# HGRN2 heads: schedule of the meta-token output turn and gating, the level-5 score blend, and one rotary follow-up step

A Trainium2 kernel in raw Bass, reviewed for correctness before it was run.

## The reference

~~~python
import math
import jax
import jax.numpy as jnp
from jax import lax
import numpy as np
D_MODEL = 1024
BATCH = 1
SEQ = 512
DEPTH = 2
N_META = 16
HG_HEADS = 8
HG_KDIM = 128
HG_VDIM = 128
HG_WIDTH = HG_HEADS * HG_VDIM
HG_QK_WIDTH = HG_HEADS * HG_KDIM
CHUNK = 16
AT_HEADS = 8
AT_HEAD_DIM = 64
AT_WIDTH = AT_HEADS * 2 * AT_HEAD_DIM
MIX_WIDTH = HG_WIDTH + AT_WIDTH
Q_BLOCK = 128
ROPE_THETA = 10000.0
NORM_EPS = 1e-6
F_FLOOR = 1e-30
IN_COLS = (HG_QK_WIDTH, HG_QK_WIDTH, HG_QK_WIDTH, HG_WIDTH, HG_WIDTH,
           AT_WIDTH, AT_WIDTH, AT_WIDTH, AT_WIDTH)
IN_WIDTH = 9216
kernel_name = "hymba_hgrn2_diffattn_encoder"
def rmsnorm(x, g):
    xf = x.astype(jnp.float32)
    ms = jnp.mean(xf * xf, axis=-1, keepdims=True)
    return xf * lax.rsqrt(ms + NORM_EPS) * g.astype(jnp.float32)
def rope_tables(L):
    inv = ROPE_THETA ** (-jnp.arange(0, AT_HEAD_DIM, 2, dtype=jnp.float32) / AT_HEAD_DIM)
    ang = jnp.arange(L, dtype=jnp.float32)[:, None] * inv[None, :]
    return jnp.cos(ang), jnp.sin(ang)
def apply_rope(t, cos, sin):
    tf = t.astype(jnp.float32)
    half = AT_HEAD_DIM // 2
    t1, t2 = tf[..., :half], tf[..., half:]
    c = cos[None, :, None, None, :]
    s = sin[None, :, None, None, :]
    return jnp.concatenate([t1 * c - t2 * s, t2 * c + t1 * s], axis=-1)
def hgrn2_chunk_scan(q, k, v, log_f):
    Bs, L, H, K = q.shape
    V = v.shape[-1]
    N = L // CHUNK
    q, k, log_f = (t.reshape(Bs, N, CHUNK, H, K) for t in (q, k, log_f))
    v = v.reshape(Bs, N, CHUNK, H, V)
    b = jnp.cumsum(log_f, axis=2)
    b_last = b[:, :, -1:]
    mask = jnp.tril(jnp.ones((CHUNK, CHUNK), dtype=bool))[:, :, None, None]
    diff = b[:, :, :, None] - b[:, :, None, :]
    dec = jnp.where(mask, jnp.exp(jnp.where(mask, diff, 0.0)), 0.0)
    att = jnp.einsum('bnthk,bnshk,bntshk->bnhts', q, k, dec)
    o_intra = jnp.einsum('bnhts,bnshv->bnthv', att, v)
    q_dec = q * jnp.exp(b)
    k_dec = k * jnp.exp(b_last - b)
    decay = jnp.exp(b_last[:, :, 0])
    def step(S, xs):
        qd, kd, vn, dn = xs
        o = jnp.einsum('bthk,bhkv->bthv', qd, S)
        S = dn[..., None] * S + jnp.einsum('bthk,bthv->bhkv', kd, vn)
        return S, o
    xs = (jnp.moveaxis(q_dec, 1, 0), jnp.moveaxis(k_dec, 1, 0),
          jnp.moveaxis(v, 1, 0), jnp.moveaxis(decay, 1, 0))
    S0 = jnp.zeros((Bs, H, K, V), jnp.float32)
    _, o_inter = lax.scan(step, S0, xs)
    o = o_intra + jnp.moveaxis(o_inter, 0, 1)
    return o.reshape(Bs, L, H, V)
def hgrn2_mixer(q, fz_fwd, fz_bwd, i_v, gate, lb, norm_gain):
    Bs, L = q.shape[:2]
    qh = q.reshape(Bs, L, HG_HEADS, HG_KDIM).astype(jnp.float32)
    vh = i_v.reshape(Bs, L, HG_HEADS, HG_VDIM).astype(jnp.float32)
    def gates(z, lb_dir):
        z = z.reshape(Bs, L, HG_HEADS, HG_KDIM).astype(jnp.float32)
        lb_dir = lb_dir.reshape(HG_HEADS, HG_KDIM)
        f = lb_dir + (1.0 - lb_dir) * jax.nn.sigmoid(z)
        k_in = (1.0 - lb_dir) * jax.nn.sigmoid(-z)
        log_f = jnp.log(jnp.maximum(f, F_FLOOR))
        return k_in, log_f
    k_f, a_f = gates(fz_fwd, lb[0])
    k_b, a_b = gates(fz_bwd, lb[1])
    flip = lambda t: jnp.flip(t, axis=1)
    o = hgrn2_chunk_scan(qh, k_f, vh, a_f) + \
        flip(hgrn2_chunk_scan(flip(qh), flip(k_b), flip(vh), flip(a_b)))
    g = gate.reshape(Bs, L, HG_HEADS, HG_VDIM).astype(jnp.float32)
    o = rmsnorm(o, norm_gain) * jax.nn.silu(g)
    return o.reshape(Bs, L, HG_WIDTH)
def diff_attention_mixer(q, k, v, gate, lam_vecs, subln_g, layer_idx, cos, sin):
    Bs, L = q.shape[:2]
    qh = apply_rope(q.reshape(Bs, L, AT_HEADS, 2, AT_HEAD_DIM), cos, sin)
    kh = apply_rope(k.reshape(Bs, L, AT_HEADS, 2, AT_HEAD_DIM), cos, sin)
    vh = v.reshape(Bs, L, AT_HEADS, 2 * AT_HEAD_DIM).astype(jnp.float32)
    lam_init = 0.8 - 0.6 * math.exp(-0.3 * layer_idx)
    lv = lam_vecs.astype(jnp.float32)
    lam = jnp.exp(jnp.sum(lv[0] * lv[1])) - jnp.exp(jnp.sum(lv[2] * lv[3])) + lam_init
    nb = -(-L // Q_BLOCK)
    pad = nb * Q_BLOCK - L
    qp = jnp.pad(qh, ((0, 0), (0, pad), (0, 0), (0, 0), (0, 0)))
    qb = qp.reshape(Bs, nb, Q_BLOCK, AT_HEADS, 2, AT_HEAD_DIM).transpose(1, 0, 2, 3, 4, 5)
    scale = AT_HEAD_DIM ** -0.5
    def block(qblk):
        s = jnp.einsum('bqhcd,bkhcd->bhcqk', qblk, kh) * scale
        p = jax.nn.softmax(s, axis=-1)
        p_diff = p[:, :, 0] - lam * p[:, :, 1]
        return jnp.einsum('bhqk,bkhv->bqhv', p_diff, vh)
    o = lax.map(block, qb)
    o = o.transpose(1, 0, 2, 3, 4).reshape(Bs, nb * Q_BLOCK, AT_HEADS, 2 * AT_HEAD_DIM)[:, :L]
    g = gate.reshape(Bs, L, AT_HEADS, 2 * AT_HEAD_DIM).astype(jnp.float32)
    o = rmsnorm(o, subln_g) * (1.0 - lam_init) * jax.nn.silu(g)
    return o.reshape(Bs, L, AT_WIDTH)
def setup_inputs(seed: int = 0) -> dict:
    key = jax.random.key(seed)
    ks = jax.random.split(key, 10)
    f32 = jnp.float32
    return {
        "x": jax.random.normal(ks[0], (BATCH, SEQ, D_MODEL), f32),
        "meta_tokens": jax.random.normal(ks[1], (N_META, D_MODEL), f32),
        "norm_g": 1.0 + 0.02 * jax.random.normal(ks[2], (DEPTH, D_MODEL), f32),
        "w_in": jax.random.normal(ks[3], (DEPTH, D_MODEL, IN_WIDTH), f32) * D_MODEL ** -0.5,
        "hg_lb_logits": jax.random.normal(ks[4], (DEPTH, 2, HG_QK_WIDTH), f32),
        "hg_norm_g": 1.0 + 0.02 * jax.random.normal(ks[5], (DEPTH, HG_VDIM), f32),
        "diff_lambda": 0.1 * jax.random.normal(ks[6], (DEPTH, 4, AT_HEAD_DIM), f32),
        "diff_subln_g": 1.0 + 0.02 * jax.random.normal(ks[7], (DEPTH, 2 * AT_HEAD_DIM), f32),
        "w_out": jax.random.normal(ks[8], (DEPTH, MIX_WIDTH, D_MODEL), f32) * MIX_WIDTH ** -0.5,
        "final_norm_g": 1.0 + 0.02 * jax.random.normal(ks[9], (D_MODEL,), f32),
    }
def reference(x, meta_tokens, norm_g, w_in, hg_lb_logits, hg_norm_g, diff_lambda,
              diff_subln_g, w_out, final_norm_g):
    dtype = x.dtype
    Bs = x.shape[0]
    meta = jnp.broadcast_to(meta_tokens[None].astype(dtype), (Bs, N_META, D_MODEL))
    h = jnp.concatenate([meta, x], axis=1)
    L = h.shape[1]
    cos, sin = rope_tables(L)
    lbp = jax.nn.softmax(hg_lb_logits.astype(jnp.float32), axis=0)
    lbs = jnp.cumsum(lbp, axis=0) - lbp[0:1]
    split_idx = [int(s) for s in np.cumsum(IN_COLS)[:-1]]
    for l in range(DEPTH):
        u = rmsnorm(h, norm_g[l]).astype(dtype)
        p = u @ w_in[l]
        hq, hf_f, hf_b, hi, hgt, aq, ak, av, agt = jnp.split(p, split_idx, axis=-1)
        o_h = hgrn2_mixer(hq, hf_f, hf_b, hi, hgt, lbs[l], hg_norm_g[l])
        o_a = diff_attention_mixer(aq, ak, av, agt, diff_lambda[l], diff_subln_g[l], l, cos, sin)
        mixed = jnp.concatenate([o_h, o_a], axis=-1).astype(dtype)
        h = h + mixed @ w_out[l]
    out = rmsnorm(h, final_norm_g).astype(dtype)
    return out[:, N_META:]
_drawn_inputs = setup_inputs
def setup_inputs(seed=0):
    import zlib
    import numpy as np
    out = dict(_drawn_inputs(seed))
    spreads = {}
    factors = {'hg_norm_g': 4.737, 'diff_subln_g': 6.23, 'final_norm_g': 2.855}
    for name, (base, spread) in spreads.items():
        noise = np.random.default_rng([zlib.crc32(name.encode()), seed]).standard_normal(out[name].shape)
        drawn = base * np.exp(spread * noise) if base else spread * noise
        out[name] = jnp.asarray(drawn.astype(out[name].dtype))
    for name, factor in factors.items():
        out[name] = (out[name] * factor).astype(out[name].dtype)
    return out
~~~

## The kernel before

This version passed the check below.

Parts that the change does not touch are left out, as marked.

~~~python
import math
from contextlib import ExitStack
import concourse.bass as bass
import numpy as np
from concourse import mybir
P = 128
DEPTH = 2
D_MODEL = 1024
N_META = 16
SEQ = 512
T = N_META + SEQ
HALF = T // 2
HG_HEADS = 8
AT_HEADS = 8
AT_HEAD_DIM = 64
HEADS = HG_HEADS + AT_HEADS
KT = D_MODEL // P
IN_TILES = 9216 // P
OUT_TILES = D_MODEL // P
NORM_EPS = 1e-6
F_FLOOR = 1e-30
ROPE_THETA = 10000.0
N_CHUNKS = SEQ // P
HALF_CHUNK = P // 2
N_RAW = 2
N_CUT = 3
BLOCK = 32
N_BLOCKS = P // BLOCK
LEVELS = 8
META_LEVELS = 5
HG_TILES = ("zf", "zb", "q", "v", "g")
AT_TILES = ("aq", "ak", "av", "ag")
LAST = DEPTH - 1
SCALED = ("zf", "zb", "q", "v", "g", "av", "ag")
REAL_ONLY = ("zb", "q", "g", "aq", "ag", "outA", "outB", "outC")
STAGE_USE = {"zf": 0, "zb": 1, "g": 2, "aq": 0, "ak": 1, "ag": 2}
TOTALS_AT = {}
# ... lines 38 to 41 left out
TOTALS = _at
EARLY_TILES = 4
EARLY_K = KT - 1
def layer_units():
    units = []
    for c in range(HEADS):
        units += [(what, c, i, c - 1) for i, what in enumerate(HG_TILES if c < HG_HEADS else AT_TILES)]
        if c == HG_HEADS + 1:
            units += [("outA", c, j, c - 1) for j in range(OUT_TILES)]
    units += [("outB", HEADS, j, HEADS - 1) for j in range(EARLY_TILES)]
    units += [("outB", HEADS, j, HEADS) for j in range(EARLY_TILES, EARLY_TILES + 2)]
    units += [("outC", HEADS, 0, HEADS)]
    return units + [("outB", HEADS, j, HEADS) for j in range(EARLY_TILES + 2, OUT_TILES)]
UNITS = layer_units()
LAYER_UNITS = len(UNITS)
FIRST_UNIT = {c: next(i for i, u in enumerate(UNITS) if u[1] == c and u[0] != "outA") for c in range(HEADS)}
OUT_A_END = max(i for i, u in enumerate(UNITS) if u[0] == "outA") + 1
OUT_B = UNITS.index(("outB", HEADS, 0, HEADS - 1))
OUT_LATE = OUT_B + EARLY_TILES
OUT_C = OUT_LATE + 2
TILE_ORDER = (EARLY_TILES, EARLY_TILES + 1, *range(EARLY_TILES), *range(EARLY_TILES + 2, OUT_TILES))
CUT_AFTER = {OUT_C: range(EARLY_TILES + 2), OUT_C + 1: (EARLY_TILES + 2,), OUT_C + 2: (EARLY_TILES + 3,)}
THIRD_UNIT = 2
WARM_UP = 18
TURN_KEYS = LEVELS + 1
HG_STEPS = LEVELS + 5
KF, KB, QB, QF = range(4)
TURNS = LEVELS - 1
GROUP = 3
GROUPS = (LEVELS - 2) // GROUP
GROUP_STEPS = (5, 8)
FIRST_READ = 6
BLENDS = 5
META_AT = P
COPIES = LEVELS - 2
READY = LEVELS + 1
AT_STEPS = 2 * 6 + 1
HG_FEED = (2, 4, 5, 3, 3, 3, 3, 3, 3, 3, 3, 3, 2)
SHORT_FEED = (2, 4, 5, 3, 3, 3, 3, 3, 3, 2, 3, 3, 2)
AT_FEED = (3, 3, 3, 2, 2, 3, 2, 3, 2, 3, 2, 2, 2)
LAST_FEED = (3, 3, 3, 3, 2, 2, 2, 2, 2, 2, 2, 1, 1)
# ... lines 83 to 126 left out
def unit_of(tile):
    return next(i for i, u in enumerate(UNITS) if u[0] == "outB" and u[2] == tile)
def short(l, what):
    return l == LAST and what in REAL_ONLY
# ... lines 131 to 136 left out
TURNED_BY_PE = (HG_HEADS - 1, HEADS - 2, HEADS - 1)
# ... lines 138 to 153 left out
def gated_by(l, what, c):
    at = l * (3 * HG_HEADS + AT_HEADS)
    if what == "ag":
        return at + 3 * HG_HEADS + c - HG_HEADS + 1
    return at + 3 * c + STAGE_USE[what] + 1
# ... lines 159 to 167 left out
LANDED = landed()
# ... lines 169 to 171 left out
        while at in taken:
            at += 1
        steps[i] = at
        taken.add(at)
    return steps
RAISED = raised()
def late_by(c, s, steps):
    return [i for i in LANDED if LANDED[i] + steps.get(UNITS[i][0], steps["any"]) == HG_STEPS * c + s]
def units_taken(c, s):
    return late_by(c, s, {"av": 0 if c == HG_HEADS else 1, "any": 0})
def units_gated(c, s):
    return [i for i in late_by(c, s, {"any": 1}) if UNITS[i][0] in ("zf", "zb", "g", "ag")]
def units_raised(c, s):
    return [i for i in RAISED if RAISED[i] == HG_STEPS * c + s]
def units_cut(c, s):
    return [i for i in RAISED if RAISED[i] + 1 == HG_STEPS * c + s]
def units_followed(c, s):
    wide = c == HG_HEADS
    return late_by(c, s, {"ak": 2 if wide else 1, "ag": 2 if wide else 3, "outA": 0, "outB": 0, "any": 2})
def split_turn(c, i):
    return c == HG_HEADS or c > HG_HEADS + 1 and UNITS[i][0] == "ak"
def turns_finished(c, s):
    return [i for i in units_followed(c, s - 1) if UNITS[i][0] in ("aq", "ak") and split_turn(c + 1, i)]
def value_unit(c):
    return FIRST_UNIT[c] + (3 if c < HG_HEADS else 2)
def values_taken():
    return {c + 1: HG_STEPS * c + s for c in range(HEADS - 1) for s in range(HG_STEPS)
            if value_unit(c + 1) in units_taken(c, s)}
VALUES_TAKEN = values_taken()
LAYER_STEPS = HEADS * HG_STEPS + 2
def load_step(u):
    l, i = divmod(u - N_RAW - N_CUT, LAYER_UNITS)
    if i < len(HG_TILES):
        return l * LAYER_STEPS - 1
    if i in RAISED:
        return l * LAYER_STEPS + min(RAISED[i] + 1, HEADS * HG_STEPS)
    return l * LAYER_STEPS + HEADS * HG_STEPS
def encoder_trunk(nc, x_t, w_units, norm_g, lb_logits, hg_gain, lambdas, at_gain, final_g,
# ... lines 210 to 213 left out
    ALU = mybir.AluOpType
    ACT = mybir.ActivationFunctionType
    X = mybir.AxisListType.X
    ctx = ExitStack()
    with ctx:
        def sb(name, shape, dt=f32):
            return ctx.enter_context(nc.sbuf_tensor(name, shape, dt))
        def sem(name):
            return ctx.enter_context(nc.semaphore(name))
# ... lines 223 to 229 left out
        w_lo = sb("w_lo", [P, N_CUT, KT, P], f32r)
        masks = sb("masks", [P, LEVELS - 1, HALF_CHUNK], i32)
        ident = sb("ident", [P, P])
        ones = sb("ones", [P, P])
        cos_sin = sb("cos_sin", [P, 2, T])
# ... lines 235 to 256 left out
        k_low = sb("k_low", [P, 2, T], f32r)
        gates = sb("gates", [P, 2, T])
        k_levels = (qk_dec[:, 0, 0, :], qk_dec[:, 0, 1, :], decay[:, 2, :])
        q_levels = (q_level[:, 0, :], q_level[:, 1, :], decay[:, 3, :])
# ... lines 261 to 263 left out
        v_scratch = nc.dram_tensor("v_scratch", (P, N_BLOCKS, N_CHUNKS * BLOCK), f32, kind="Internal").ap()
        o_scratch = nc.dram_tensor("o_scratch", (P, N_BLOCKS, N_CHUNKS * BLOCK), f32, kind="Internal").ap()
# ... lines 266 to 273 left out
        score_meta = sb("score_meta", [P, P])
        o_rows = sb("o_rows", [P, N_CHUNKS + 1, P])
        o_sums = sb("o_sums", [P, N_CHUNKS + 1])
        o_inv = sb("o_inv", [P, N_CHUNKS + 1])
        rows_base = sb("rows_base", [P, N_CHUNKS])
        rows_rms = sb("rows_rms", [P, N_CHUNKS])
        minus_half = sb("minus_half", [P, N_CHUNKS + 1])
        mixed_t = sb("mixed_t", [P, T])
        sq = mixed_t
        rms_inv = sb("rms_inv", [P, T])
        eps_count = sb("eps_count", [P, 1])
# ... lines 285 to 288 left out
        proj = [ctx.enter_context(nc.psum_tensor(f"proj{i}", [P, 2, 512], f32)) for i in range(2)]
        pair = ctx.enter_context(nc.psum_tensor("pair", [P, 2, 512], f32))
        far = ctx.enter_context(nc.psum_tensor("far", [P, 2, 512], f32))
        main, meta = far[:, 0, :], far[:, 1, :]
        consts_in = sem("consts_in")
        masks_in = sem("masks_in")
# ... lines 295 to 467 left out
        def near_result():
            return meta[:, 2 * P:4 * P].rearrange("p (c n) -> p c n", c=N_CHUNKS)
        def meta_result(lv):
            if lv == META_LEVELS - 1:
                return pair[0:BLOCK, 0, 2 * P:2 * P + N_META]
            at = META_AT + lv * N_META
            return meta[0:BLOCK, at:at + N_META]
        def block_mask(lv):
            return masks[:, lv - 1, :].unsqueeze(1).to_broadcast([P, N_CHUNKS, HALF_CHUNK])
        def token_blocks(x, b):
            return x[:, N_META:T].rearrange("p (c b r) -> p c b r", c=N_CHUNKS, r=BLOCK)[:, :, b, :]
        def facing_totals(m, first):
            at = gate_f[:, :, 0:T] if m == 1 else totals[:, :, TOTALS_AT[m]:TOTALS]
            skip = 1 if m == N_META else 0
            n_pairs = (T if m < N_META else SEQ) // (2 * m)
            across = at.ap[1][0]
            start, stride = (skip + 1, across - 1) if first == KF else (across + skip + 1, -across - 1)
            return bass.AP(tensor=at.tensor, offset=at.offset + start,
                           ap=[at.ap[0], [stride, 2], [2, n_pairs], [0, m]])
        def o_landing(c):
            if c < HG_HEADS:
                return o_rows[:, 0:N_CHUNKS, :].rearrange("p c n -> p (c n)")
            return ops[:, 0, 0, 0:SEQ]
        def gain_of(l, c):
            return (g_hg if c < HG_HEADS else g_at)[:, l:l + 1]
        def v_main(j):
            return v_rows[:, :, j, :]
        block = ctx.enter_context(nc.Block())
        @block.sync
        def _(sp):
            def stack_other(a):
                sp.wait_ge(stack_lo, 4 * a + 2)
                for comp, rows in enumerate(comps):
                    sp.dma_start(q_stack[comps[1 - comp], comp, :].bitcast(f32), gate_f[rows, 2, :])\
                        .then_inc(stacked, 16)
                sp.wait_ge(stack_hi, 4 * (a + 1))
                for comp, rows in enumerate(comps):
                    sp.dma_start(k_stack[comps[1 - comp], comp, :].bitcast(f32),
                                 k_stack[rows, comp, :].bitcast(f32)).then_inc(stacked, 16)
            def load(u):
                if u == 1:
                    for k in range(1, KT):
                        sp.dma_start(h[:, k, :], x_t[:, k, :]).then_inc(x_in[k], 16)
                if u == N_RAW:
                    for dst, src in ((ident[:, :], identity), (lb[:, :, :], lb_logits), (g_hg[:, :], hg_gain),
                                     (g_at[:, :], at_gain), (g_final[:, :], final_g),
                                     (lam_in[:, :, :, :], lambdas)):
# ... lines 515 to 582 left out
        def _(pool):
# ... lines 584 to 589 left out
            pool.memset(cols[:, 7, :], 0.0).then_inc(pads_set, 1)
            pool.memset(o_rows[:, N_CHUNKS, :], 0.0).then_inc(pads_set, 1)
            pool.memset(k_low[:, :, :].bitcast(f32), 0.0).then_inc(pads_set, 1)
            pool.memset(parity[:, :, :], 0.0).then_inc(pads_set, 1)
# ... lines 594 to 602 left out
            def cut_mixed(n):
                pool.wait_ge(mix_hi_ready, n + 1)
                ts = tokens(n // HEADS, "outA")
                pool.tensor_tensor(mix_lo[:, n % 8, ts], mixed_t[:, ts],
                                   mix_hi[:, n % 8, ts].bitcast(f32), ALU.subtract)\
                    .then_inc(mix_lo_ready, 1)
# ... lines 609 to 621 left out
            def gate_rows(l, c):
# ... lines 623 to 628 left out
                ts = tokens(l, "g")
                pool.tensor_tensor(gates[:, c % 2, ts], stage[:, use % 2, 0, ts], stage[:, use % 2, 1, ts], ALU.mult)\
                    .then_inc(stage_read, 1)
            for l in range(DEPTH):
# ... lines 633 to 645 left out
        def _(act):
# ... lines 647 to 746 left out
            def copy_v(n):
                act.wait_ge(v_turned, n + 1)
                act.activation(v_meta[0:N_META, :], meta[0:N_META, 0:P], ACT.Copy).then_inc(v_ready, 1)
            def scale_output(n):
                act.wait_ge(o_inv_ready, n + 1)
# ... lines 752 to 798 left out
            def hgrn(l, c, s):
# ... lines 800 to 822 left out
                if s == HG_STEPS - 1:
                    if c > 0:
                        act.wait_ge(mixed, n)
                    elif n > 0:
                        act.wait_ge(main_turned, mains_turned(n))
                        act.wait_ge(meta_turned, metas_turned(n))
                    act.wait_ge(o_done, g + 1)
                    chunks = query_chunks(l)
# ... lines 831 to 853 left out
            def attend(l, c, s):
# ... lines 855 to 869 left out
                if comp == 0 and 2 <= i < 2 + chunks:
                    j = i - 2
                    rows = P if j < 4 else N_META
                    if j == 0:
                        if sent_round(c - 1):
                            act.wait_ge(o_blocked, rounds_before(n))
                        else:
                            act.wait_ge(main_turned, mains_turned(n))
                        act.wait_ge(meta_turned, metas_turned(n))
                    act.wait_ge(pv_done, chunks_before + j + 1)
                    inv = row_inv[0:rows, j % 2, 0:1]
# ... lines 881 to 901 left out
            def round_mixed(l, c):
# ... lines 903 to 906 left out
                ts = tokens(l, "outA")
                act.activation(mix_hi[:, c % 8, ts], mixed_t[:, ts], ACT.Copy).then_inc(mix_hi_ready, 1)
            act.wait_ge(ones_set, 4)
            act.wait_ge(pads_set, 6)
# ... lines 911 to 981 left out
        def _(dve):
# ... lines 983 to 1170 left out
            def finish_turn(l, i):
# ... lines 1172 to 1178 left out
                if c > HG_HEADS:
                    dve.wait_ge(stack_lo, 4 * (l * AT_HEADS + c - HG_HEADS))
                dve.tensor_tensor(gate_f[:, 0 if what == "aq" else 1, ts], a, b, ALU.add).then_inc(stage_read, 1)
            def stack_low(a, i):
                for comp, rows in enumerate(comps):
                    dve.wait_ge(stack_hi, 4 * a + 2 * i + comp + 1)
                    low = gate_f[rows, 2, :] if i == 0 else k_low[rows, comp, :]
                    dve.tensor_tensor(low, gate_f[rows, i, :],
                                      (q_stack, k_stack)[i][rows, comp, :].bitcast(f32),
                                      ALU.subtract).then_inc(stack_lo, 1)
            def blend_level(g, lv):
                dve.wait_ge(levels_done, g * GROUPS + group_of(lv) + 1)
                if g == 0:
# ... lines 1192 to 1234 left out
            def face_keys(g, c):
                dve.wait_ge(qk_ready, g * READY + 2)
                part, blocks, half, _ = halves_of(c, KF, 1, 0, T).ap
                keys, queries = halves_of(c, KF, 1, 0, T), halves_of(c, QB, 1, 0, T)
                keys = bass.AP(tensor=keys.tensor, offset=keys.offset, ap=[part, half, blocks])
                queries = bass.AP(tensor=queries.tensor, offset=queries.offset + half[0],
                                  ap=[part, [-half[0], 2], blocks])
                dve.tensor_tensor(next_dots(), keys, queries, ALU.mult).then_inc(dots_ready, 1)
            def widen_keys(g, c, lv):
                m = 2 ** (lv - 1)
# ... lines 1245 to 1252 left out
            def widen_queries(g, c, lv):
                m = 2 ** (lv - 1)
                dve.wait_ge(qk_ready, g * READY + lv + 1)
                if lv > 1:
                    dve.wait_ge(q_copied, g * COPIES + lv - 1)
                queries = moved_halves(c, QB, m)
                dve.tensor_tensor(queries, queries, facing_totals(m, QB), ALU.mult).then_inc(qk_ready, 1)
            def chain_back(l, g):
                dve.wait_ge(kv_done, 2 * g + 1)
# ... lines 1262 to 1283 left out
            def scale_output(n):
                dve.wait_ge(o_inv_ready, n + 1)
                rows = o_rows[:, 0:N_CHUNKS, :]
                ins = dve.tensor_tensor(rows, rows, o_inv[:, 0:N_CHUNKS].unsqueeze(2)
                                        .to_broadcast([P, N_CHUNKS, P]), ALU.mult)
                if n // HEADS < LAST:
                    step(ins)
                    rows = o_rows[0:N_META, N_CHUNKS, :]
                    ins = dve.tensor_scalar(rows, rows, o_inv[0:N_META, N_CHUNKS:N_CHUNKS + 1], None, ALU.mult)
                ins.then_inc(o_scaled, 1)
            def block_output(n):
                dve.wait_ge(o_scaled, n + 1)
                dve.wait_ge(v_written, 16 * N_BLOCKS * (n + 2))
                dve.transpose(blocks[:, :].rearrange("p (j h r) -> p h j r", j=N_BLOCKS, r=BLOCK),
                              o_rows[:, 0:N_CHUNKS, :].rearrange("p h (j c) -> p h j c", c=BLOCK))\
                    .then_inc(o_blocked, 1)
            def gate_main(l, c):
                n = l * HEADS + c
                dve.wait_ge(stage_read, 3 * n + 3)
                if n > 0:
                    dve.wait_ge(mix_lo_ready, n)
                out, by = mixed_t[:, N_META:T], gates[:, c % 2, N_META:T]
                if sent_round(c):
                    dve.wait_ge(o_landed, 16 * (rounds_before(n) + 1))
                    rows = o_landing(c + 1).rearrange("p (i h r) -> p h i r", i=N_BLOCKS, r=BLOCK)
                    out, by = (x.rearrange("p (h i r) -> p h i r", i=N_BLOCKS, r=BLOCK) for x in (out, by))
                else:
                    dve.wait_ge(main_turned, mains_turned(n) + 1)
                    rows = main[:, :]
                ins = dve.tensor_tensor(out, rows, by, ALU.mult)
                if l < LAST and not last_is_main(c):
                    step(ins)
                else:
                    ins.then_inc(mixed, 1)
            def gate_meta(l, c):
                if l == LAST:
                    return
                n = l * HEADS + c
                if last_is_main(c):
                    dve.wait_ge(stage_read, 3 * n + 3)
                    dve.wait_ge(mix_lo_ready, n)
                dve.wait_ge(meta_turned, metas_turned(n) + 1)
                dve.tensor_tensor(mixed_t[:, 0:N_META], meta[:, 0:N_META], gates[:, c % 2, 0:N_META], ALU.mult)\
                    .then_inc(meta_mixed if last_is_main(c) else mixed, 1)
            def hgrn(l, c, s):
                n, g = l * HEADS + c, l * HG_HEADS + c
                if s == 0:
                    if c > 0:
                        start_operands(l, c)
                    if c == 2:
                        scale_tables(l)
                elif s == 1:
                    face_keys(g, c)
                    widen_keys(g, c, 1)
                    total_pairs(1)
                elif s <= LEVELS:
                    lv = s - 1
                    if s == block_step(c) and c > 0:
                        block_output(n - 1)
                    widen_queries(g, c, lv)
                    if lv < TURNS:
                        widen_keys(g, c, lv + 1)
                    if lv < TURNS:
                        total_pairs(lv + 1)
                    if s == FIRST_READ:
                        blend_level(g, 3)
                        blend_near(g)
                    elif s == FIRST_READ + 1:
                        blend_level(g, 4)
                        if l < LAST:
                            copy_meta_levels(g)
                elif s == TURN_KEYS:
                    blend_level(g, 5)
                    if c > 0:
                        gate_main(l, c - 1)
                elif s == TURN_KEYS + 1:
                    chain_back(l, g)
                elif s == TURN_KEYS + 2:
                    chain_forward(g)
                    if c > 0:
                        gate_meta(l, c - 1)
            def row_max(a, i, comp):
                rows = P if i < 4 else N_META
                dve.wait_ge(s_done, 2 * before(a, 5, AT_HEADS) + 2 * i + comp + 1)
                dve.tensor_reduce(neg_max[0:rows, i % 2, comp:comp + 1], pair[0:rows, :, both],
                                  axis=mybir.AxisListType.XY, op=ALU.max, negate=True)\
                    .then_inc(max_ready, 1)
            def attend(l, c, s):
                a = l * AT_HEADS + c - HG_HEADS
                i, comp = s // 2, s % 2
                chunks, chunks_before = query_chunks(l), before(a, 5, AT_HEADS)
                if i < chunks:
                    row_max(a, i, comp)
                if s == 1:
                    scale_output(l * HEADS + c - 1)
                if s == block_step(c) and sent_round(c - 1):
                    block_output(l * HEADS + c - 1)
                if s == gate_step(c):
                    gate_main(l, c - 1)
                if s == 2:
                    gate_meta(l, c - 1)
                if comp == 0 and 1 <= i < 1 + chunks:
                    j = i - 1
# ... lines 1387 to 1411 left out
            for l in range(DEPTH):
# ... lines 1413 to 1417 left out
                    if l == i == 0:
                        evacuate(l, 1)
                        prepare_lower_bounds()
                    if i == 2:
                        start_operands(l, 0)
                block_values(l, 0)
                for c in range(HEADS):
                    for s in range(steps_of(c)):
                        ahead = [i for i in units_followed(c, s) if UNITS[i][0] in ("outA", "outB")]
                        for i in ahead:
                            follow(l, i)
                        if c == HG_HEADS:
                            cut_after(l, units_cut(c, s))
                        (hgrn if c < HG_HEADS else attend)(l, c, s)
                        if l == c == 0 and s == TURN_KEYS:
                            prepare_gains()
                        for i in turns_finished(c, s):
                            finish_turn(l, i)
                        for i in range(2):
                            if s == low_steps(l, c)[i] and HG_HEADS <= c + 1 < HEADS:
                                stack_low(l * AT_HEADS + c + 1 - HG_HEADS, i)
                        for i in units_taken(c, s):
                            evacuate(l, i)
                        if c + 1 < HEADS and HG_STEPS * c + s == VALUES_TAKEN[c + 1]:
                            block_values(l, c + 1)
                        for i in units_followed(c, s):
                            if i not in ahead:
                                follow(l, i)
                        if c != HG_HEADS:
                            cut_after(l, units_cut(c, s))
                scale_output(l * HEADS + HEADS - 1)
                for i in units_left(HEADS - 1):
                    follow(l, i)
                cut_after(l, units_cut(HEADS, 0))
                cut_after(l, units_cut(HEADS, 1))
                gate_main(l, HEADS - 1)
                gate_meta(l, HEADS - 1)
                for i in range(OUT_LATE, OUT_C):
                    follow(l, i)
# ... lines 1457 to 1479 left out
        def _(pe):
            def piece(l, i, k):
                what, c, j, _ = UNITS[i]
                t = l * LAYER_UNITS + i
                if k == 0:
# ... lines 1485 to 1489 left out
                    elif t >= 2:
                        pe.wait_ge(evacuated[t % 2], evac_count(t - 2))
                    if what == "outA":
                        pe.wait_ge(mix_lo_ready, l * HEADS + HG_HEADS)
                if i == OUT_B or (i == OUT_LATE and k == EARLY_K):
# ... lines 1495 to 1497 left out
                if i == 0:
                    tile = tile_order(l)[k]
                    pe.wait_ge(u_lo_ready, l * KT + k + 1)
                hi, lo = (mix_hi, mix_lo) if what in ("outA", "outB") else (u_hi, u_lo)
                wh, wl = w_hi[:, t % N_CUT, tile, :], w_lo[:, t % N_CUT, tile, :]
                for w, x, p in ((wh, hi, 0), (wh, lo, 1), (wl, hi, 2)):
# ... lines 1504 to 1536 left out
            def warm_up():
                pe.wait_ge(ones_set, 1)
                for i in range(WARM_UP):
                    at = i % N_CHUNKS * P
                    bank = (main, meta, pair[:, 0, :], pair[:, 1, :])[i // N_CHUNKS % 4]
                    pe.matmul(bank[:, at:at + P], ones[:, :], ones[:, :], start=True, stop=True)
            def half_piece(b, k):
# ... lines 1544 to 1558 left out
            def sum_last(b):
# ... lines 1560 to 1562 left out
                for j in range(2 * b, 2 * b + 2):
                    ins = pe.matmul(meta[:, j:j + 1], decay[:, (KT - 1) % 4, chunk(j)], ones[:, 0:1],
                                    start=True, stop=True)
                ins.then_inc(last_summed, 1)
            def turn_rows(j, halves_now=(0, 1)):
                for half in halves_now:
# ... lines 1569 to 1578 left out
                    for tile in range(4 * half, 4 * half + 4):
                        at = (tile - 4 * half) * P
                        ins = pe.transpose(turned_out(j, half)[:, at:at + P],
                                           gained_out(tile)[:, j * P:(j + 1) * P], ident[:, :])
                    ins.then_inc(out_turned, 1)
            def turn_v(l, c):
# ... lines 1585 to 1588 left out
                if l * HEADS + c > 0:
                    pe.wait_ge(o_taken, l * HEADS + c)
                pe.transpose(meta[0:N_META, 0:P], v_t[:, 0:N_META], ident[:, :]).then_inc(v_turned, 1)
            def near_level(l, g):
                if g == 0:
# ... lines 1594 to 1604 left out
            def level(l, g, lv):
                pe.wait_ge(k_copied, g * COPIES + lv - 1)
                pe.wait_ge(q_copied, g * COPIES + lv - 1)
                keys, queries = level_keys(lv), level_queries(lv)
                if lv < META_LEVELS and l < LAST:
                    pe.matmul(meta_result(lv), keys[:, 0:BLOCK], queries[:, 0:N_META], start=True, stop=True)
                for j in range(N_CHUNKS):
                    for b in range(N_BLOCKS):
                        at = N_META + j * P + b * BLOCK
                        if lv == LEVELS - 1:
                            facing, wide, to = N_META + j * P + (1 - b // 2) * HALF_CHUNK, HALF_CHUNK, 0
                        else:
                            other = b ^ 1 if lv == LEVELS - 2 else b
                            facing, wide, to = N_META + j * P + other * BLOCK, BLOCK, other % 2 * BLOCK
                        ins = pe.matmul(level_result(lv)[b * BLOCK:(b + 1) * BLOCK, j, to:to + wide],
                                        keys[:, at:at + BLOCK], queries[:, facing:facing + wide],
                                        start=True, stop=True)
                return ins
            def level_group(l, g, first):
                if first == 2:
                    near_level(l, g)
                for lv in range(first, first + GROUP):
                    ins = level(l, g, lv)
                ins.then_inc(levels_done, 1)
            def turn_main(n):
                if sent_round(n % HEADS):
                    return
                pe.wait_ge(o_scaled, n + 1)
                for j in range(N_CHUNKS):
                    ins = pe.transpose(main[:, j * P:(j + 1) * P], o_rows[:, j, :], ident[:, :])
                ins.then_inc(main_turned, 1)
            def turn_meta(n):
                if n // HEADS == LAST:
                    return
                pe.wait_ge(o_scaled, n + 1)
                pe.transpose(meta[:, 0:P], o_rows[:, N_CHUNKS, :], ident[:, :])\
                    .then_inc(meta_turned, 1)
            def hgrn(l, c, s):
                n, g = l * HEADS + c, l * HG_HEADS + c
                if 3 <= s <= LEVELS:
                    if s == 3:
                        if n > 0:
                            pe.wait_ge(o_taken, n)
                        if c > 0:
                            pe.wait_ge(states_ready, g)
                        if n > 0 and c == 0:
                            pe.wait_ge(mixed, n)
                    if s in GROUP_STEPS:
                        level_group(l, g, 2 + GROUP * GROUP_STEPS.index(s))
                elif s == TURN_KEYS:
                    pe.wait_ge(blended, g * BLENDS + 3)
                    if l < LAST:
                        pe.wait_ge(meta_read, g + 1)
                    turn_v(l, c)
                    pe.wait_ge(k_widened, (g + 1) * TURNS)
                    pe.wait_ge(blended, g * BLENDS + 4)
                    for j in range(first_back(l), N_CHUNKS):
                        ins = pe.transpose(pair[:, 0, j * P:(j + 1) * P], ops[:, c % 2, KB, chunk(j)],
                                           ident[:, :])
                    ins.then_inc(k_turned, 1)
                    if c > 0:
                        turn_main(n - 1)
                elif s == TURN_KEYS + 1:
                    pe.wait_ge(blended, (g + 1) * BLENDS)
                    pe.wait_ge(far_halves, 2 * (g + 1))
                    for j in range(N_CHUNKS - 1):
                        pe.transpose(pair[:, 1, j * P:(j + 1) * P], ops[:, c % 2, KF, chunk(j)], ident[:, :])
                    pe.wait_ge(v_ready, n + 1)
                    pe.transpose(meta[0:N_META, 0:P], ops[:, c % 2, KF, 0:N_META], ident[:, :])\
                        .then_inc(k_turned, 1)
                    pe.wait_ge(k_ready, 2 * g + 1)
                    pe.wait_ge(v_landed, 16 * (n + 1))
                    for j in range(first_back(l), N_CHUNKS):
                        ins = pe.matmul(pair[:, 0, j * P:(j + 1) * P], cols[:, j, :], v_main(j),
                                        start=True, stop=True)
                    ins.then_inc(kv_done, 1)
                elif s == TURN_KEYS + 2:
                    pe.wait_ge(k_ready, 2 * g + 2)
                    pe.matmul(pair[:, 1, 0:P], cols[:, 7, :], v_meta[:, :], start=True, stop=True)
                    for j in range(N_CHUNKS - 1):
                        ins = pe.matmul(pair[:, 1, (j + 1) * P:(j + 2) * P], cols[:, 4 + j, :],
                                        v_main(j), start=True, stop=True)
                    ins.then_inc(kv_done, 1)
                    if c > 0:
                        turn_meta(n - 1)
                elif s == HG_STEPS - 1:
                    pe.wait_ge(states_ready, g + 1)
                    pe.wait_ge(score_filled, g + 1)
                    if c > 0:
                        pe.wait_ge(mixed, n)
                    for j in range(N_CHUNKS):
                        out = main[:, j * P:(j + 1) * P]
                        pe.matmul(out, score[:, j, :], v_main(j), start=True, stop=False)
                        done = pe.matmul(out, ops[:, c % 2, QF, chunk(j)], state_f[:, j, :], start=False,
                                         stop=(j == 3))
                        if j < 3:
                            pe.matmul(out, ops[:, c % 2, QB, chunk(j)], state_b[:, j + 1, :],
                                      start=False, stop=True)
                        else:
                            ins = done
                    if l < LAST:
                        out = meta[:, 0:P]
                        pe.matmul(out, score_meta[:, :], v_meta[:, :], start=True, stop=False)
                        ins = pe.matmul(out, ops[:, c % 2, QB, 0:P], state_b[:, 0, :], start=False, stop=True)
                    ins.then_inc(o_done, 1)
            def attend(l, c, s):
# ... lines 1711 to 1731 left out
                if s == 2:
                    pe.wait_ge(v_ready, n + 1)
                    turn_main(n - 1)
                    turn_meta(n - 1)
                if comp == 0 and 2 <= i < 2 + chunks:
                    j = i - 2
# ... lines 1738 to 1740 left out
                    for kk in range(4):
                        pe.matmul(meta[:, 0:P], cols[:, kk, :], v_main(kk),
                                  start=(kk == 0), stop=False)
                    pe.matmul(meta[:, 0:P], cols[:, 4, :], v_meta[:, :],
                              start=False, stop=True).then_inc(pv_done, 1)
                if comp == 1 and 1 <= i < 1 + chunks:
# ... lines 1747 to 1757 left out
                    for kk in range(4):
                        pe.transpose(main[:, kk * P:kk * P + rows], p[:, chunk(kk)], ident[0:rows, 0:rows])
                    pe.transpose(meta[0:N_META, 0:rows], p[:, 0:N_META], ident[0:rows, 0:rows])\
                        .then_inc(p_turned, 1)
            for l in range(DEPTH):
# ... lines 1763 to 1776 left out
                turn_main(l * HEADS + HEADS - 1)
                turn_meta(l * HEADS + HEADS - 1)
                for k in range(EARLY_K - 2, EARLY_K):
                    piece(l, OUT_LATE, k)
# ... lines 1781 to 1804 left out
def packed_weights(w_in, w_out):
    units = np.empty((DEPTH * LAYER_UNITS, P, KT, P), w_in.dtype)
    turn = np.arange(P).reshape(2, 2, 32).transpose(0, 2, 1).reshape(P)
    group = {"q": 0, "zf": 1, "zb": 2, "v": 3, "g": 4, "aq": 5, "ak": 6, "av": 7, "ag": 8}
    for l in range(DEPTH):
        for i, (what, c, j, _) in enumerate(UNITS):
            if what == "outC":
                tile = w_out[l][-P:].reshape(P, KT, P).transpose(1, 0, 2).reshape(D_MODEL, P)
            elif what in ("outA", "outB"):
                rows = slice(0, D_MODEL) if what == "outA" else slice(D_MODEL, 2 * D_MODEL)
                tile = w_out[l][rows, j * P:(j + 1) * P]
            else:
                at = group[what] * D_MODEL + (c % HG_HEADS) * P
                tile = w_in[l][:, at:at + P]
                if what in ("aq", "ak"):
                    tile = tile[:, turn]
            units[l * LAYER_UNITS + i] = tile.reshape(KT, P, P).transpose(1, 0, 2)
    return units
def constants():
    s, t = np.meshgrid(np.arange(P), np.arange(P), indexing="ij")
    level = np.zeros((P, P), np.int64)
    for lv in range(1, LEVELS):
        level[(s ^ t) >= 2 ** (lv - 1)] = lv
    level = np.concatenate([level[i:i + HALF_CHUNK, i:i + HALF_CHUNK] for i in range(0, P, HALF_CHUNK)])
# ... lines 1829 to 1837 left out
def kernel(x, meta_tokens, norm_g, w_in, hg_lb_logits, hg_norm_g, diff_lambda, diff_subln_g,
# ... lines 1839 to 1862 left out
    args = [nc.dram_tensor(k, v.shape, mybir.dt.from_np(v.dtype), kind="ExternalInput").ap()
            for k, v in arrays.items()]
    out = nc.dram_tensor("out_t", (N_CHUNKS, P, 2, SEQ), mybir.dt.float32, kind="ExternalOutput").ap()
# ... lines 1866 to 1869 left out
~~~

## The change

The change shortens the tail of each HGRN2 head. The previous head's meta-token rows are now transposed and gated at step `TURN_KEYS`, right after the main gating, instead of two steps later among the state-chain work. The transpose lands in columns `2 * P:3 * P` of the `meta` bank, which the near-level scores have vacated, so it need not wait for the values and keys that pass through columns `0:P`. The level-5 blend moves to the end of step `LEVELS` so that the PE can reuse `pair` sooner, and the first attention head's query follow-up slides one step to even out the vector engine's load.

~~~diff
--- before.py
+++ after.py
@@ -186,9 +186,10 @@
 def units_cut(c, s):
     return [i for i in RAISED if RAISED[i] + 1 == HG_STEPS * c + s]
 def units_followed(c, s):
     wide = c == HG_HEADS
-    return late_by(c, s, {"ak": 2 if wide else 1, "ag": 2 if wide else 3, "outA": 0, "outB": 0, "any": 2})
+    queries = 3 if c == HG_HEADS - 1 else 2
+    return late_by(c, s, {"aq": queries, "ak": 2 if wide else 1, "ag": 2 if wide else 3, "outA": 0, "outB": 0, "any": 2})
 def split_turn(c, i):
     return c == HG_HEADS or c > HG_HEADS + 1 and UNITS[i][0] == "ak"
 def turns_finished(c, s):
     return [i for i in units_followed(c, s - 1) if UNITS[i][0] in ("aq", "ak") and split_turn(c + 1, i)]
@@ -487,8 +488,10 @@
         def o_landing(c):
             if c < HG_HEADS:
                 return o_rows[:, 0:N_CHUNKS, :].rearrange("p c n -> p (c n)")
             return ops[:, 0, 0, 0:SEQ]
+        def meta_turn():
+            return meta[:, 2 * P:3 * P]
         def gain_of(l, c):
             return (g_hg if c < HG_HEADS else g_at)[:, l:l + 1]
         def v_main(j):
             return v_rows[:, :, j, :]
@@ -1322,9 +1325,10 @@
                 if last_is_main(c):
                     dve.wait_ge(stage_read, 3 * n + 3)
                     dve.wait_ge(mix_lo_ready, n)
                 dve.wait_ge(meta_turned, metas_turned(n) + 1)
-                dve.tensor_tensor(mixed_t[:, 0:N_META], meta[:, 0:N_META], gates[:, c % 2, 0:N_META], ALU.mult)\
+                rows = (meta_turn() if c < HG_HEADS - 1 else meta)[:, 0:N_META]
+                dve.tensor_tensor(mixed_t[:, 0:N_META], rows, gates[:, c % 2, 0:N_META], ALU.mult)\
                     .then_inc(meta_mixed if last_is_main(c) else mixed, 1)
             def hgrn(l, c, s):
                 n, g = l * HEADS + c, l * HG_HEADS + c
                 if s == 0:
@@ -1352,17 +1356,15 @@
                         blend_level(g, 4)
                         if l < LAST:
                             copy_meta_levels(g)
                 elif s == TURN_KEYS:
-                    blend_level(g, 5)
                     if c > 0:
                         gate_main(l, c - 1)
+                        gate_meta(l, c - 1)
                 elif s == TURN_KEYS + 1:
                     chain_back(l, g)
                 elif s == TURN_KEYS + 2:
                     chain_forward(g)
-                    if c > 0:
-                        gate_meta(l, c - 1)
             def row_max(a, i, comp):
                 rows = P if i < 4 else N_META
                 dve.wait_ge(s_done, 2 * before(a, 5, AT_HEADS) + 2 * i + comp + 1)
                 dve.tensor_reduce(neg_max[0:rows, i % 2, comp:comp + 1], pair[0:rows, :, both],
@@ -1432,8 +1434,10 @@
                         if l == c == 0 and s == TURN_KEYS:
                             prepare_gains()
                         for i in turns_finished(c, s):
                             finish_turn(l, i)
+                        if c < HG_HEADS and s == LEVELS:
+                            blend_level(l * HG_HEADS + c, 5)
                         for i in range(2):
                             if s == low_steps(l, c)[i] and HG_HEADS <= c + 1 < HEADS:
                                 stack_low(l * AT_HEADS + c + 1 - HG_HEADS, i)
                         for i in units_taken(c, s):
@@ -1636,10 +1640,10 @@
             def turn_meta(n):
                 if n // HEADS == LAST:
                     return
                 pe.wait_ge(o_scaled, n + 1)
-                pe.transpose(meta[:, 0:P], o_rows[:, N_CHUNKS, :], ident[:, :])\
-                    .then_inc(meta_turned, 1)
+                out = meta_turn() if n % HEADS < HG_HEADS - 1 else meta[:, 0:P]
+                pe.transpose(out, o_rows[:, N_CHUNKS, :], ident[:, :]).then_inc(meta_turned, 1)
             def hgrn(l, c, s):
                 n, g = l * HEADS + c, l * HG_HEADS + c
                 if 3 <= s <= LEVELS:
                     if s == 3:
@@ -1663,8 +1667,9 @@
                                            ident[:, :])
                     ins.then_inc(k_turned, 1)
                     if c > 0:
                         turn_main(n - 1)
+                        turn_meta(n - 1)
                 elif s == TURN_KEYS + 1:
                     pe.wait_ge(blended, (g + 1) * BLENDS)
                     pe.wait_ge(far_halves, 2 * (g + 1))
                     for j in range(N_CHUNKS - 1):
@@ -1684,10 +1689,8 @@
                     for j in range(N_CHUNKS - 1):
                         ins = pe.matmul(pair[:, 1, (j + 1) * P:(j + 2) * P], cols[:, 4 + j, :],
                                         v_main(j), start=True, stop=True)
                     ins.then_inc(kv_done, 1)
-                    if c > 0:
-                        turn_meta(n - 1)
                 elif s == HG_STEPS - 1:
                     pe.wait_ge(states_ready, g + 1)
                     pe.wait_ge(score_filled, g + 1)
                     if c > 0:
~~~

## The check

The check is the build for the chip, then a run in the instruction-level simulator with its race detector on. The run must end, and the outputs must be finite and agree with the reference within bounds. The ways it can end:

A. it passes
B. a data race: two accesses to the same memory (SBUF, PSUM or DRAM) that nothing orders, a PSUM bank conflict among them
C. a semaphore race: a wait that different increments can meet, or an increment or clear that is not ordered with a wait and can change what the wait sees
D. deadlock or hang: instructions wait on each other for ever, whether the build finds the cycle, the simulator stops, or the run times out
E. NaN or inf turns up in an output or on the way
F. wrong values: finite, but they differ from the reference by more than the check allows
G. a read of memory that was never written or still holds another tile's data, or an access out of bounds
H. the build refuses the kernel: no space, an operand or instruction that the hardware rules do not allow, or a check of the builder such as low-precision accumulation
I. the chip stops the program with an error

## The review, before the run

**PSUM bank `far[:, 1]` (`meta`): the main risk.** Three things now share this 2 KiB bank around `TURN_KEYS`.
- Values: PE `turn_v` writes `meta[0:N_META, 0:P]`. ACT `copy_v` reads it after `v_turned` and raises `v_ready`.
- Meta rows: PE `turn_meta` writes `meta[:, 2 * P:3 * P]`. DVE `gate_meta` reads it and raises `mixed`.
- Keys: at `TURN_KEYS + 1` PE transposes KF into `meta[0:N_META, 0:P]`. The `k_ready` counts show that it is copied out.

Before the change, `turn_meta` ran at `TURN_KEYS + 2`, behind `pe.wait_ge(v_ready, n + 1)` and `pe.wait_ge(k_ready, 2 * g + 2)`. Every earlier reader of the bank had finished by then. `gate_meta` was closed by `pe.wait_ge(mixed, n)` before the next PE write there.

After the change, PE passes only these waits between `turn_v` and `turn_meta`: `k_widened`, `blended >= g * BLENDS + 4` and `o_scaled >= n`. None of them implies that `copy_v(n)` has read. The `v_ready` wait comes a step later. The PE write to partitions 0–127 and the ACT read of partitions 0–15 are therefore unordered in one bank and quadrant.

A second pair follows. `gate_meta` reads columns `2P:2P+16` while PE at `TURN_KEYS + 1` transposes KF into the same bank. PE waits there for `blended`, `far_halves` and `v_ready`. The last visible DVE signal among these is the level-5 blend, which now precedes `gate_meta` in DVE order. The `mixed` wait comes only at `HG_STEPS - 1`.

The bytes are disjoint in both pairs. The Trainium skill's PSUM page says that disjoint columns of one bank and quadrant still collide when two engines meet there.

The old code appears to follow that rule. It waits for `blended >= g * BLENDS + 3` and `meta_read` before `turn_v`, although the near and meta-level results lie at columns `P` and above. `meta_result` also sends level 4 to `pair`, although `meta` has free columns.

Heads c = 1..7 of layer 0 are exposed. In layer 1 `turn_meta` returns at once.

**Near scores against the new landing.** `blend_near` is DVE's second visible blend, and the base needed its read finished by the `blended + 3` wait. The bytes at `2P:3P` are free by then. The next head's near scores come after `mixed`. Safe.

**Both sides agree on the landing.** PE tests `n % HEADS < HG_HEADS - 1` and DVE tests `c < HG_HEADS - 1`. Head 7 and the attention heads stay at `0:P`. Safe.

**Semaphore counts.** `meta_turned` and `mixed` still get one increment per head in the same order. `gate_main` still precedes `gate_meta`, so its `stage_read` and `mix_lo_ready` waits still cover it. `blended` keeps its order. Safe.

**Deadlock over blend 5.** It waits for the PE group at s = 8. That group needs level-7 queries, which ACT copies at s = 7, once DVE has widened them there with `lv = 6`. With `HG_FEED` the cumulative pieces are 2, 6, 11, 14, 17, 20, 23, 26, 29, 32, 35, 38, 40. In heads 3 to 6 units end at steps 1, 2, 5, 8 and 10; at 8 PE runs the group before it feeds any piece, and the unit that starts there needs only the evacuation of the one that ended at 5. PE therefore does not need an evacuation queued behind the blend.

`gate_meta` at s = 9 needs only PE work whose DVE inputs precede it. No cycle found.

**The `aq` shift.** Only head 8's queries land during c = 7, early in the head. Landing plus three stays inside it, so the follow-up is neither lost nor doubled. `turns_finished` moves with it. `low_steps` is not shown, and a first `stack_low` before the new finish would hang. This is a small residual risk.

**Numerics and shapes.** The arithmetic is the same and the `[P, P]` transpose fits the bank. Safe.

**Least trust:** `turn_meta(n - 1)` at `TURN_KEYS`, ahead of the `v_ready` wait. If the detector compares only bytes, the version passes.

A 0.30, B 0.59, C 0.02, D 0.05, E 0.01, F 0.01, G 0.01, H 0.005, I 0.005
Forecast: B.

## The result

The version failed with a data race.

~~~text
PsumBankConflict: PSUM bank conflict (core 0): Activation READ(far) and the earlier PE WRITE(far) both use PSUM bank 7, partitions 0-31, and nothing orders them: the earlier instruction is PE instruction #924 and engine Activation is only synchronized with PE instructions through #919. Two engines may not access one 2048-byte PSUM bank within the same 32-partition quadrant at the same time, reads included and whether or not their bytes overlap (here partitions 0-127 on PE and 0-15 on Activation): the bank is one single-ported RAM per partition and the hardware does not arbitrate. On trn2 the NEFF runs to completion and NRT reports TRAINIUM_NC_ERROR_TYPE_PSUM_COLLISION (NRT_EXEC_COMPLETED_WITH_ERR, code 1004), a colliding read can return corrupted data and a colliding Activation or DVE write is mostly dropped; measured for every pairing of a PE write, an Activation read or write and a DVE read or write in one block, clean across quadrants and across banks. Order the two with a semaphore wait, or put them on different banks. (neuron-cc's scheduler fences such pairs, in a pass concourse does not run; Tile serializes the accesses to each PSUM bank.)
Prior Instruction I-9903 :  PE Matmult wait:S[o_scaled]>=1 out=[dt.float32@far_set+768:[[1024, 128], [1, 128]]] in=[dt.float32@ident_set:[[128, 128], [1, 128]], dt.float32@o_rows_set+512:[[640, 128], [1, 128]]] start_tensor_calc=True stop_tensor_calc=True is_transpose=True tile_size=(128, 128) tile_position=(0, 0)  update:S[meta_turned]++1
Current Instruction I-1683 : ACT Activation wait:S[v_turned]>=2 out=[dt.float32@v_meta_set:[[128, 16], [1, 128]]] in=[dt.float32@far_set+512:[[1024, 16], [1, 128]], 0, 1, 0] func=ActivationFunctionType.Copy  update:S[v_ready]++1
~~~

## The repair

A later version passed the same check. Against the failing version:

~~~diff
--- before.py
+++ after.py
@@ -484,19 +484,19 @@
             across = at.ap[1][0]
             start, stride = (skip + 1, across - 1) if first == KF else (across + skip + 1, -across - 1)
             return bass.AP(tensor=at.tensor, offset=at.offset + start,
                            ap=[at.ap[0], [stride, 2], [2, n_pairs], [0, m]])
         def o_landing(c):
             if c < HG_HEADS:
                 return o_rows[:, 0:N_CHUNKS, :].rearrange("p c n -> p (c n)")
             return ops[:, 0, 0, 0:SEQ]
         def meta_turn():
-            return meta[:, 2 * P:3 * P]
+            return main[:, 0:P]
         def gain_of(l, c):
             return (g_hg if c < HG_HEADS else g_at)[:, l:l + 1]
         def v_main(j):
             return v_rows[:, :, j, :]
         block = ctx.enter_context(nc.Block())
         @block.sync
         def _(sp):
             def stack_other(a):
                 sp.wait_ge(stack_lo, 4 * a + 2)
~~~

## Why

**The fault.** The change puts `turn_meta(n - 1)` directly after `turn_main(n - 1)` at `TURN_KEYS`, and lands it in `return meta[:, 2 * P:3 * P]`. `meta` is `far[:, 1, :]`, one PSUM bank. In the same step PE has just run `turn_v`, which transposes the value rows into `meta[0:N_META, 0:P]`. ACT reads those in `copy_v` and only then raises `v_ready`. PE's wait `pe.wait_ge(v_ready, n + 1)` stands one step later, at `TURN_KEYS + 1`.

Between the two PE writes the shown waits are on `k_widened`, `blended` and, inside `turn_meta`, `o_scaled`. None of these tells PE that `copy_v` has read. The column offset keeps the bytes apart, but the checker requires two engines' accesses to one bank and 32-partition quadrant to be ordered.

**The message.** ACT's wait is `S[v_turned]>=2`, so this is `copy_v(1)`. PE's wait is `S[o_scaled]>=1`, so this is `turn_meta(0)`, called with n = 1. The place is therefore layer 0, head c = 1, the first head for which the moved call exists.

PE's output `far_set+768` is 512 + 256, columns `2 * P:3 * P` of `meta`. ACT's input `far_set+512` is column 0 of the same bank. PE covers partitions 0-127 and ACT 0-15, so both use quadrant 0-31 of bank 7. ACT is synchronized only through PE #919. That fits #919 being the `turn_v` transpose that raised `v_turned`, with #924 after it. How the numbers between them are spent depends on lines left out.

**Why the base was ordered.** There `turn_meta(n - 1)` ran at `TURN_KEYS + 2`. It came after the `v_ready` wait in PE order and after `pe.wait_ge(k_ready, 2 * g + 2)`.

**Other pairs the change opens.** `gate_meta` now reads `meta` on DVE at `TURN_KEYS`. No line shown orders that read with ACT's `copy_v` read of the same bank. Nor does any line shown order it with PE's KF transpose into `meta[0:N_META, 0:P]`, since the `mixed` wait comes only at `HG_STEPS - 1`. The check reported one conflict, so these two are read from the code and no run shows them.

**The repair.** One line differs: `meta_turn()` returns `main[:, 0:P]`. `main` is `far[:, 0, :]`, the other bank of `far`. The PE write and DVE's `gate_meta` read both leave the bank that `copy_v` and the KF transpose use. This cures all three pairs; it does not merely quiet the detector.

In the code shown, PE next writes `main` at `HG_STEPS - 1`, behind `pe.wait_ge(mixed, n)`. `gate_meta` supplies an increment of `mixed` for these heads when it follows `gate_main`. The previous head's output in `main` was released by `o_taken` at s == 3.

`turn_main` would also write `main` in this step. It returns when `sent_round` holds, and `TURNED_BY_PE` begins with head 7, which suggests that heads 0 to 6 return. `sent_round` and `level_result` are left out, so whether `main` is otherwise idle at `TURN_KEYS` rests on the repaired version's pass.

A `v_ready` wait ahead of `turn_meta` would order the reported pair, but would leave `gate_meta` against the KF transpose (not run).

**Not involved.** The `aq` delay in `units_followed` and the earlier level-5 blend remain in the passing version. Head 7 and the attention heads keep `meta[:, 0:P]`.

## On a chip

Yes, if the two accesses meet in time. The Trainium skill's page on PSUM says the hardware does not arbitrate when two engines use one bank and quadrant: the run ends with status 1004 and colliding reads mostly return wrong data, which here could put wrong value rows in `v_meta`. How often they would meet on a chip is not shown.

## The review in hindsight

The forecast was right, and it named the exact pair. The deciding step was listing PE's waits between `turn_v` and the moved `turn_meta` and finding that "None of them implies that `copy_v(n)` has read." It then applied the bank-and-quadrant rule instead of stopping at disjoint columns. It also placed the exposure correctly, at heads 1 to 7 of layer 0; the message shows head 1.

There is one real gap. The review paired PE against ACT and PE against DVE, but not ACT against DVE. `copy_v` and the moved `gate_meta` both read `meta`, and nothing shown orders them. The PSUM page counts two reads as a collision too, so the line `elif s == TURN_KEYS:` with `gate_meta(l, c - 1)` gave a third pair.

The hedge "If the detector compares only bytes, the version passes" stands beside the 0.30 given to a pass, although ending B of the check names a PSUM bank conflict. The review's own reading of the base, whose waits guard `meta` beyond the bytes in use, already spoke against it.

## What to carry to other kernels

When a PSUM write moves earlier, list every other engine's access to that bank and quadrant that may still be open at the new place, and name the wait that closes each one. Free columns in the bank are not enough: two engines conflict even where their bytes are disjoint, and two reads count. Move the consumer's read through the same list, because it meets the accesses that follow. If no existing wait closes the pairs, look for a bank that is idle over the whole interval, as the repair did.
